# A change to a kernel

A Trainium2 kernel in raw Bass. Each change is traced through the code before it is run; then its result is given, and at the end why.

## The inputs

From the reference program:

~~~python
D_MODEL = 1024
BATCH = 1
SEQ = 1024
DEPTH = 1
GRID_W = 64
CTX_LEN = 256
D_SSD = D_MODEL
SSD_HEADDIM = 64
SSD_HEADS = D_SSD // SSD_HEADDIM
SSD_GROUPS = 4
SSD_HEADS_PER_GROUP = SSD_HEADS // SSD_GROUPS
SSD_STATE = 128
CONV_W = 5
CHUNK = 128
CONV_DIM = D_SSD + 2 * SSD_GROUPS * SSD_STATE
D_FOURIER = D_MODEL // 2
FOURIER_GROUPS = 4
FOURIER_CH = D_FOURIER // FOURIER_GROUPS
D_MIX = D_SSD + D_FOURIER
D_PROJ = D_SSD + CONV_DIM + 2 * SSD_HEADS + D_FOURIER
N_EXPERT_GROUPS = 4
EXPERTS_PER_GROUP = 8
N_EXPERTS = N_EXPERT_GROUPS * EXPERTS_PER_GROUP
TOP_K_INNER = 2
D_EXPERT = D_MODEL // 2
EXPERT_BLOCK = 128
EPS = 1e-6
SSM_WIDTH = D_MODEL // 2
SSM_GROUP_CH = 16
SSM_GROUPS = SSM_WIDTH // SSM_GROUP_CH
SSM_STATE = 64
SGU_WIDTH = D_MODEL // 2
SGU_HEADS = 8
SGU_HEAD_DIM = SGU_WIDTH // SGU_HEADS
SGU_CHUNK = 128
IN_WIDTH = SSM_WIDTH + 2 * SGU_WIDTH
N_GROUPS = 4
N_EXPERTS_2 = N_GROUPS * EXPERTS_PER_GROUP
TOP_K = 2
D_FF_EXPERT = D_MODEL // 2
def setup_inputs(seed=0):
    out = dict(first_inputs(seed))
    for name, value in second_inputs(seed + 1).items():
        if name != "x":
            out[name + "_2"] = value
    return out
def setup_inputs(seed=0):
    import zlib
    import numpy as np
    out = dict(_drawn_inputs(seed))
    spreads = {}
    factors = {}
    for name, (base, spread) in spreads.items():
        noise = np.random.default_rng([zlib.crc32(name.encode()), seed]).standard_normal(out[name].shape)
        drawn = base * np.exp(spread * noise) if base else spread * noise
        out[name] = jnp.asarray(drawn.astype(out[name].dtype))
    for name, factor in factors.items():
        out[name] = (out[name] * factor).astype(out[name].dtype)
    return out
~~~

## The kernel

This version passes the check below. Parts that the changes do not touch are left out, as marked.

~~~python
from contextlib import ExitStack
import concourse.bass as bass
from concourse import mybir
P = 128
D = 1024
SEQ = 1024
T = SEQ // P
J = D // P
N_EXPERTS = 32
SB = 64
PAIR = P + SB
NPAIR = 32
# ... lines 13 to 29 left out
def moe_phase(nc, tag, x_in, mod, norm_w, w_rg, b_rg, w_re, b_re, w_gate, w_up, w_down, final_w, x_out, yrows, pool_dma):
# ... lines 31 to 36 left out
    NE, NG = w_gate.shape[0], w_re.shape[0]
# ... lines 38 to 41 left out
    with ExitStack() as ctx:
        def sb(name, shape, dt=F32):
            return ctx.enter_context(nc.sbuf_tensor(f"{tag}_{name}", shape, dt))
        def sem(name):
            return ctx.enter_context(nc.semaphore(f"{tag}_{name}"))
        X = sb("X", [P, T, D])
        ident = sb("ident", [P, P])
# ... lines 49 to 56 left out
        rstd = sb("rstd", [P, T])
# ... lines 58 to 69 left out
        with ExitStack() as c2:
# ... lines 71 to 74 left out
            RXS = 4
            xs = sb2("xs", [P, RXS, D])
# ... lines 77 to 108 left out
            M2 = sb2("M2", [P, T, NE])
# ... lines 110 to 139 left out
            s_sq = sem("sq")
            s_var = sem("var")
            s_rstd = sem("rstd")
            s_sqrt = sem("sqrt")
            s_xm = sem("xm")
            s_xs = sem("xs")
            s_tr = sem("tr")
# ... lines 147 to 440 left out
        expert_pairs(nc, tag, w_a, w_b, s_wa, s_wb, piece, NE, NF, xr_dram, slot_tok, blk_dram, yrows, ident, s_idx, s_xb, sem, idx_a, idx_b, x_a, x_b, tab, s_tab, mod[5 * D:6 * D])
        with ExitStack() as c2:
# ... lines 443 to 450 left out
            s_sd = sem("sd")
# ... lines 452 to 457 left out
            with nc.Block() as block:
# ... lines 459 to 468 left out
                def _(v):
# ... lines 470 to 475 left out
                    for t in range(T + 1):
# ... lines 477 to 483 left out
                        if t >= 1:
# ... lines 485 to 487 left out
                            v.wait_ge(s_sd, u + 1)
# ... lines 489 to 492 left out
                def _(act):
                    for t in range(T + 1):
                        if t < T:
                            act.wait_ge(s_ga[t % GA], 32 * (t // GA + 1))
                            nc.scalar.activation(ya[:, t, :], ya[:, t, :], ACT.Copy, scale=gate1[:, t:t + 1]).then_inc(s_a, 1)
                        if t >= 1:
# ... lines 499 to 504 left out
                            nc.scalar.activation(rstd[:, u:t], ss[:, u:t], ACT.Sqrt).then_inc(s_sd, 1)
# ... lines 506 to 512 left out
def expert_pairs(nc, tag, w_a, w_b, s_wa, s_wb, piece, NE, NF, xr_dram, slot_tok, blk_dram, yrows, ident, s_idx, s_xb, sem, idx_a, idx_b, x_a, x_b, tab, s_tab, g2):
# ... lines 514 to 739 left out
def mod_phase(nc, rows, w, b, out):
# ... lines 741 to 743 left out
    with ExitStack() as ctx:
# ... lines 745 to 750 left out
        s_c, s_b, s_silu, s_mm, s_row, s_out = (ctx.enter_context(nc.semaphore(f"mod_{k}"))
# ... lines 752 to 793 left out
def mod_tiles(nc, ctx, parts, acc):
# ... lines 795 to 803 left out
    s_z, s_c, s_b, s_silu, s_mm, s_row, s_out = (ctx.enter_context(nc.semaphore(f"mt_{k}"))
# ... lines 805 to 854 left out
H, G, HD, NS, CW = 16, 4, 64, 128, 5
HG = H // G
NC = 256 // P
TT = T + NC
# ... lines 859 to 861 left out
def mixer1_in(nc, x_t, c_t, mod, norm1, w_v, conv_w, conv_b, ssd_norm, dt_bias, a_log, ident, masks, cwb, bT, cT,
# ... lines 863 to 881 left out
    with ExitStack() as ctx:
        def sb(name, shape, dt_=F32):
            return ctx.enter_context(nc.sbuf_tensor(f"xp_{name}", shape, dt_))
        def sem(name):
            return ctx.enter_context(nc.semaphore(f"xp_{name}"))
# ... lines 887 to 895 left out
        ss, rstd = sb("ss", [P, TT]), sb("rstd", [P, TT])
        col = sb("col", [P, 2, 3, J])
        bias, alog = sb("bias", [P, 2 * H]), sb("alog", [P, 2 * H])
# ... lines 899 to 901 left out
        zrow = steps[:, :, :, :].rearrange("p n t h -> p (n t h)")[:, 8 * TT * 2 * H - D:]
        assert 4 * TT * 2 * H >= D
        y_r = yrows.rearrange("(b p) d -> b p d", p=P)
        ZB, ZN = 6, 16 * y_r.shape[0]
# ... lines 906 to 912 stand in the diff
        pt2 = pt[:, :, :].rearrange("p (r a) (b c) -> p r (a b) c", r=2, c=P)
        s_x = [sem(f"x{r}") for r in range(4)]
        s_raw = [sem(f"raw{r}") for r in range(2)]
        s_to = [sem(f"to{r}") for r in range(4)]
# ... lines 917 to 924 stand in the diff
            sem(k) for k in ("db", "de", "da", "dl", "dc", "dv", "at", "ad", "dx"))
        def slot(q):
            return pt[:, q % 4, :]
        with nc.Block() as block:
            @block.gpsimd
            def _(pool):
# ... lines 931 to 933 left out
                for tile, op, sign in ((ident, ALU.is_equal, 1), (LE_, ALU.is_ge, 1), (GT, ALU.is_gt, -1),
                                       (GE, ALU.is_ge, -1), (LT, ALU.is_gt, 1)):
                    nc.gpsimd.affine_select(out=tile[:, :], in_=ONE[:, :], compare_op=op, fill=0.0, base=0,
                                            pattern=[[sign, P]], channel_multiplier=-sign).then_inc(s_mask, 1)
            @block.sync
            def _(sp):
# ... lines 940 to 950 left out
                r0 = 0
                for src in (conv_w.rearrange("k (m p) -> (k m) p", p=P), conv_b.rearrange("(m p) -> m p", p=P),
                            ssd_norm.rearrange("(m p) -> m p", p=P)):
                    sp.dma_start(rows[r0:r0 + src.shape[0], :], src).then_inc(s_cin, 16)
# ... lines 955 to 961 stand in the diff
                            for c, src in enumerate((norm1, mod[k, D:2 * D], mod[k, 0:D])):
                                sp.dma_start(col[:, k, c, :], src.rearrange("(p j) -> p j", j=J)).then_inc(s_par, 16)
                    if t in (1, 2):
                        weights(t - 1)
                sp.dma_start(bias[:, :], dt_bias.rearrange("d h -> (d h)").partition_broadcast(P)).then_inc(s_din, 16)
# ... lines 967 to 981 left out
            def _(pe):
                def tile(t):
                    pe.wait_ge(s_xs, t + 1)
                    if t == 0:
# ... lines 986 to 993 stand in the diff
                    pe.wait_ge(s_lo, n + 1)
                    if n < 2:
                        pe.wait_ge(s_tl, (4, T, TT)[g])
                    if i >= 4:
# ... lines 998 to 1005 left out
                def free(q):
                    if q < 4:
                        pe.wait_ge(s_nev, TT)
                    else:
                        pe.wait_ge(s_te, q - 3)
                def turn(m):
                    pe.wait_ge(s_xc, m + 1)
                    for g, (t0, nt) in enumerate(tgroups):
                        free(3 * m + g)
                        for k in range(nt):
                            a = (t0 + k) * P if t0 < T else C0 + k * P
                            last = nc.tensor.transpose(slot(3 * m + g)[:, k * P:(k + 1) * P], xc[:, m % 2, a:a + P], ident[:, :])
                        last.then_inc(s_tq, 1)
                def steps_turned():
                    pe.wait_ge(s_ev, done[DT])
                    free(Q_DT)
                    for t in range(TT):
                        last = nc.tensor.transpose(slot(Q_DT)[:, t * 2 * H:(t + 1) * 2 * H], dtT[:, t * P:(t + 1) * P],
                                                   ident[0:2 * H, 0:2 * H])
# ... lines 1025 to 1041 left out
                pe.wait_ge(s_mask, 5)
                pe.wait_ge(s_cin, 48)
                nc.tensor.transpose(pt[:, 0, 0:NROW], rows[:, :], ident[0:NROW, 0:NROW]).then_inc(s_ct, 1)
# ... lines 1045 to 1065 left out
            def _(act):
                def high(n):
                    m = columns(n)[1]
                    act.wait_ge(s_raw[n % 2], 16 * (n // 2 + 1))
                    nc.scalar.activation(wh[:, n % 2, :, 0:m], raw[:, n % 2, :, 0:m], ACT.Copy).then_inc(s_hi, 1)
                def drain(n, g):
                    i, (a, w) = at[n, g], PARTS[g]
                    act.wait_ge(s_mm, i + 1)
                    if n < NM:
# ... lines 1075 to 1080 left out
                        nc.scalar.activation(xpad[:, n % 2, o:o + w], acc[:, i % 4, 0:w], ACT.Copy).then_inc(s_ev, 1)
                    elif n == DT:
                        nc.scalar.activation(dtT[:, a:a + w], acc[0:2 * H, i % 4, 0:w], ACT.Copy).then_inc(s_ev, 1)
                    else:
# ... lines 1085 to 1087 left out
                        nc.scalar.activation(ob[:, o % RO, :], acc[:, i % 4, :], ACT.Silu if n < F0 else ACT.Copy).then_inc(s_ev, 1)
# ... lines 1089 to 1091 left out
                def convolved(m):
# ... lines 1093 to 1096 left out
                    if m < NT:
                        nc.scalar.activation(xc[:, m % 2, :], cacc[:, :], ACT.Silu, bias=b).then_inc(s_xc, 1)
                    if 8 <= m < NT:
                        nc.scalar.activation(bT[:, m - 8, :], cacc[:, 0:SEQ], ACT.Silu, bias=b).then_inc(s_ch, 1)
                    if m >= NT:
                        nc.scalar.activation(cT[:, m - NT, :], cacc[:, 0:SEQ], ACT.Silu, bias=b).then_inc(s_xc, 1)
                def step_sizes():
# ... lines 1104 to 1107 left out
                    act.wait_ge(s_zf, ZN)
                    nc.scalar.activation(lg[:, :, :], u[:, :, :], ACT.Ln, bias=1.0).then_inc(s_de, 1)
                def decay_values():
                    act.wait_ge(s_dc, 1)
# ... lines 1112 to 1117 stand in the diff
                        if t > 0:
                            act.wait_ge(s_sq, t)
                        nc.scalar.activation(junk, xin[:, t % 4, :], ACT.Square, accum_out=ss[:, t:t + 1]).then_inc(s_sq, 1)
                    if 0 < t <= TT:
                        v = t - 1
# ... lines 1123 to 1135 stand in the diff
                    drain(n, g)
                    if done[n] == i + 1:
                        if n + 2 < NCH:
                            high(n + 2)
# ... lines 1140 to 1148 left out
            def _(v):
# ... lines 1150 to 1181 left out
                def step_sizes():
                    v.wait_ge(s_din, 32)
                    v.wait_ge(s_tq, Q_DT + 1)
                    nc.vector.tensor_tensor(draw[:, :, :], slot(Q_DT)[:, 0:TT * 2 * H].rearrange("p (t h) -> p t h", h=2 * H),
                                            bc(bias[:, :], TT, 1), ALU.add).then_inc(s_te, 1)
# ... lines 1187 to 1229 left out
                clink = Chain(v, s_col)
                for k in range(2):
                    clink(nc.vector.scalar_tensor_tensor(out=col[:, k, 0, :], in0=col[:, k, 1, :], scalar=1.0,
                                                         in1=col[:, k, 0, :], op0=ALU.add, op1=ALU.mult))
                for t in range(TT + 2):
                    if t < TT:
                        v.wait_ge(s_sq, t + 1)
                        nc.vector.tensor_scalar(ss[:, t:t + 1], ss[:, t:t + 1], 1.0 / D, EPS, ALU.mult, ALU.add).then_inc(s_var, 1)
                        v.wait_ge(s_sd, t + 1)
                        nc.vector.reciprocal(rstd[:, t:t + 1], rstd[:, t:t + 1]).then_inc(s_rstd, 1)
                    if 0 < t <= TT:
# ... lines 1241 to 1247 stand in the diff
                    if t in (3, 4):
                        low(t - 3)
                    if t > 1:
                        b = t - 2
                        v.wait_ge(s_th, b + 1)
                        k = slice(b * P, (b + 1) * P)
                        nc.vector.tensor_tensor(xl[:, :, k], tv[:, b % 2, :, :], xh[:, :, k].bitcast(F32), ALU.subtract).then_inc(s_tl, 1)
                        v.wait_ge(s_tl, b + 1)
# ... lines 1256 to 1268 left out
def ssd_scan(nc, masks, ident, xs_dram, b_dram, bT, cT, eend, etot, acs, lnd, a_dram, d_skip, z_dram, y_dram, ssq):
# ... lines 1270 to 1282 left out
    with ExitStack() as ctx:
# ... lines 1284 to 1287 left out
        def sem(name):
            return ctx.enter_context(nc.semaphore(f"ss_{name}"))
# ... lines 1290 to 1311 left out
        s_in, s_b, s_r, s_e, s_ea, s_sq, s_xe, s_h, s_cbm, s_gm, s_yo, s_y, s_cb, s_o, s_st, s_dg, s_q, s_v, s_qe = (
            sem(k) for k in ("in", "b", "r", "e", "ea", "sq", "xe", "h", "cbm", "gm", "yo", "y", "cb", "o", "st", "dg", "q", "v", "qe"))
# ... lines 1314 to 1316 left out
        with nc.Block() as block:
# ... lines 1318 to 1365 left out
            def _(pe):
# ... lines 1367 to 1405 left out
                def squares(k):
                    n, c = nth[k], jobs[lat[k]][1]
                    pe.wait_ge(s_sq, n + 1)
# ... lines 1409 to 1427 left out
            def _(act):
# ... lines 1429 to 1436 left out
                def states_products(k):
# ... lines 1438 to 1440 left out
                    nc.scalar.activation(cbm[:, :, :], p_cb[:, :, :], ACT.Copy).then_inc(s_cbm, 1)
                def keep(k):
                    act.wait_ge(s_dg, k + 1)
                    nc.scalar.activation(ysb[:, jobs[lat[k]][1], :, :], p_y[:, :, :], ACT.Copy).then_inc(s_y, 1)
                def square(k):
                    n = nth[k]
                    act.wait_ge(s_y, k + 1)
                    nc.scalar.activation(zb[:, n % 2, :, :], yz[:, n % 2, :, :], ACT.Square).then_inc(s_sq, 1)
# ... lines 1449 to 1462 left out
            def _(v):
# ... lines 1464 to 1504 left out
                for k in range(NK):
# ... lines 1506 to 1518 left out
                    if k in nth:
# ... lines 1520 to 1522 left out
                        if n >= 2:
                            v.wait_ge(s_yd[n % 2], 16 * (n // 2))
                            v.wait_ge(s_sq, n - 1)
# ... lines 1526 to 1531 left out
def fourier(nc, f_dram, fh, fl, w_four, dft, rot, mod_parts):
    C = 512
    with ExitStack() as ctx:
# ... lines 1535 to 1538 left out
        def sem(name):
            return ctx.enter_context(nc.semaphore(f"fo_{name}"))
# ... lines 1541 to 1554 left out
        with nc.Block() as block:
# ... lines 1556 to 1595 left out
            def _(act):
                mod_silu(act)
                for t in range(T):
                    act.wait_ge(s_u, t + 1)
                    nc.scalar.activation(ab[:, 0, t, :].rearrange("p (g c) -> p g c", g=G), p_u[:, t % 2, :, 0, :], ACT.Copy).then_inc(s_ev, 1)
                    nc.scalar.activation(ab[:, 1, t, :].rearrange("p (g c) -> p g c", g=G), p_u[:, t % 2, :, 1, :], ACT.Copy,
                                         scale=-1.0).then_inc(s_ev, 1)
                for k2 in range(T):
                    act.wait_ge(s_o, k2 + 1)
                    nc.scalar.activation(fh[:, :, k2::T], p_f[:, k2 % 2, :, :], ACT.Copy).then_inc(s_oe, 1)
# ... lines 1606 to 1657 left out
def split_stream(nc, ctx, tag, units, width, R):
    raw = [ctx.enter_context(nc.sbuf_tensor(f"{tag}_raw{r}", [P, width], F32)) for r in range(R)]
    s_raw = [ctx.enter_context(nc.semaphore(f"{tag}_raw{r}")) for r in range(R)]
    s_hi, s_lo = (ctx.enter_context(nc.semaphore(f"{tag}_{k}")) for k in ("hi", "lo"))
# ... lines 1662 to 1669 left out
    def scalar(act):
        for u, (_, high, _) in enumerate(units):
            act.wait_ge(s_raw[u % R], 16 * (u // R + 1))
            nc.scalar.activation(high, value(u), ACT.Copy).then_inc(s_hi, 1)
# ... lines 1674 to 1678 left out
def mix_out(nc, tag, ph, pl, part, w_parts, x_rows, gate, out_rows, R=2):
    K = ph.shape[1]
    with ExitStack() as ctx:
# ... lines 1682 to 1685 left out
        s_g = ctx.enter_context(nc.semaphore(f"{tag}_sg"))
        s_x = [ctx.enter_context(nc.semaphore(f"{tag}_sx{r}")) for r in range(2)]
        s_mm, s_t, s_y = (ctx.enter_context(nc.semaphore(f"{tag}_{k}")) for k in ("mm", "st", "sy"))
        s_o = [ctx.enter_context(nc.semaphore(f"{tag}_so{r}")) for r in range(2)]
# ... lines 1690 to 1739 left out
def mixer1_out(nc, tag, fh, fl, y_dram, ssq, ncol, w_y, w_f, x_rows, gate, out_rows):
# ... lines 1741 to 1743 left out
    with ExitStack() as ctx:
        def sb(name, shape, dt_=F32):
            return ctx.enter_context(nc.sbuf_tensor(f"{tag}_{name}", shape, dt_))
        def sem(name):
            return ctx.enter_context(nc.semaphore(f"{tag}_{name}"))
# ... lines 1749 to 1756 left out
        s_g, s_sd, s_rs, s_sc, s_hi, s_lo, s_k, s_mm, s_t, s_y = (
            sem(k) for k in ("sg", "sd", "rs", "sc", "hi", "lo", "k", "mm", "st", "sy"))
# ... lines 1759 to 1775 left out
        with nc.Block() as block:
# ... lines 1777 to 1816 left out
            def _(act):
                nc.scalar.activation(ssq[:, :], ssq[:, :], ACT.Sqrt).then_inc(s_sd, 1)
                for u, (what, k, h) in enumerate(units):
                    high, v = split(u)[0], source(u)[1]
                    if what == "w":
                        act.wait_ge(s_raw[u % R], 16 * (u // R + 1))
                        if k < KY:
                            nc.scalar.activation(high, v, ACT.Copy, scale=ncol[:, k:k + 1]).then_inc(s_hi, 1)
                        else:
                            nc.scalar.activation(high, v, ACT.Copy).then_inc(s_hi, 1)
                    else:
# ... lines 1828 to 1830 left out
                        nc.scalar.activation(high, v, ACT.Copy).then_inc(s_hi, 1)
# ... lines 1832 to 1837 left out
            def _(v):
# ... lines 1839 to 1845 left out
                def inverse(h):
                    if h == 0:
                        v.wait_ge(s_sd, 1)
# ... lines 1849 to 1875 left out
def mixer1_phase(nc, x, ctx_in, mod, norm1, w_in, conv_w, conv_b, dt_bias, a_log, d_skip, ssd_norm, w_four, w_out,
# ... lines 1877 to 1885 left out
    with ExitStack() as top:
        ident = top.enter_context(nc.sbuf_tensor("x1_ident", [P, P], F32))
        ssq = top.enter_context(nc.sbuf_tensor("x1_ssq", [P, SEQ], F32))
        cwb = top.enter_context(nc.sbuf_tensor("x1_cwb", [P, (CW + 1) * 16 + J], F32))
        with ExitStack() as mid:
# ... lines 1891 to 1893 left out
            bT, cT = sb("bT", [P, G, SEQ]), sb("cT", [P, G, SEQ])
# ... lines 1895 to 1902 left out
def store(nc, tag, src, dst):
    with nc.semaphore(f"{tag}_s") as s_st:
# ... lines 1905 to 1909 left out
def dft_tables():
# ... lines 1911 to 1913 left out
    scale = 1.0 / np.sqrt(SEQ * P)
# ... lines 1915 to 1923 left out
M2 = W2 // P
# ... lines 1925 to 1931 left out
def merge(nc, ya_dram, yb_dram, gates, w_a, w_b, m_dram):
    with ExitStack() as ctx:
# ... lines 1934 to 1937 left out
        s_g = [ctx.enter_context(nc.semaphore(f"mg_g{r}")) for r in range(4)]
        s_o = [ctx.enter_context(nc.semaphore(f"mg_o{r}")) for r in range(4)]
        s_mm, s_v, s_m = (ctx.enter_context(nc.semaphore(f"mg_{k}")) for k in ("mm", "v", "m"))
# ... lines 1941 to 1950 left out
        split_sync, split_scalar, split_vector, s_lo, _ = split_stream(nc, ctx, "mgs", units, M2 * 512, 3)
        with nc.Block() as block:
# ... lines 1953 to 1961 left out
            def _(pe):
                for i, (m, h) in enumerate(steps):
# ... lines 1964 to 1966 left out
                    for k in range(2):
# ... lines 1968 to 1970 left out
                        for j in range(M2):
                            nc.tensor.matmul(o, wh[:, n, k, j, c], yh[:, k, j, tok], start=(j == 0), stop=False)
                            nc.tensor.matmul(o, wh[:, n, k, j, c], yl[:, k, j, tok], start=False, stop=False)
                            last = nc.tensor.matmul(o, wl[:, n, k, j, c], yh[:, k, j, tok], start=False, stop=(j == M2 - 1))
# ... lines 1975 to 1999 left out
def mixer2_front(nc, h_t, mod, norm1, w_in, w_gate, b_gate, a_re, a_im, b_re, b_im, c_re, c_im, d_skip, log_step,
                 w_glu, b_glu, ln_g, ln_b, sgu_w, sgu_b, ident, ya_dram, yb_dram, gates):
    U0, A0, G0 = M2, 2 * M2, 3 * M2
    L0 = G0 + 2 * D // P
    NCH, NB = L0 + M2, G0 + 2
# ... lines 2005 to 2023 left out
    with ExitStack() as ctx:
        def sb(name, shape, dt_=F32, to=ctx):
            return to.enter_context(nc.sbuf_tensor(f"xq_{name}", shape, dt_))
        def sem(name):
            return ctx.enter_context(nc.semaphore(f"xq_{name}"))
# ... lines 2029 to 2033 left out
        bcol = sb("bcol", [P, 2 * D // P + M2])
# ... lines 2035 to 2041 left out
        pt = ctx.enter_context(nc.psum_tensor("xq_pt", [P, 4, 512], F32))
# ... lines 2043 to 2047 left out
        def rows_of(n):
            return M2 if n >= L0 else J
# ... lines 2050 to 2053 left out
        def high(act, n):
            act.wait_ge(s_raw[n % 2], 16 * (n // 2 + 1))
            k = rows_of(n)
            nc.scalar.activation(wh[:, n % 2, 0:k, :], raw[:, n % 2, 0:k, :], ACT.Copy).then_inc(s_hi, 1)
# ... lines 2058 to 2073 left out
        def gate(act, n, g):
            i, o, m = at[n, g], 2 * (n - G0) + g, n - G0
            act.wait_ge(s_mm, i + 1)
            if o >= RO:
                act.wait_ge(s_o[o % RO], 16 * (o // RO))
            nc.scalar.activation(ob[:, o % RO, :], acc[:, i % 4, :], ACT.Sigmoid, bias=bcol[:, m:m + 1]).then_inc(s_ev, 1)
            act.wait_ge(s_ev, i + 1)
            act.dma_start(gates[m // 8][m % 8][:, g * 512:(g + 1) * 512], ob[:, o % RO, :]).then_inc(s_o[o % RO], 16)
# ... lines 2082 to 2090 stand in the diff
            vv = S[:, 0:4, :].rearrange("p a (b c) -> p (a b) c", c=W2)
            bb, fb = sa("bb", [P, 2, NQ, SC]), sa("fb", [P, 2, NQ, SC])
            rev = sa("rev", [P, 2, TC, NQ])
            vch, uch = sa("vch", [P, M2, SEQ]), sa("uch", [P, M2, SEQ])
# ... lines 2095 to 2097 left out
            bsb = sa("bsb", [P, M2, P])
            tmp = sa("tmp", [P, 2, M2, P])
            stat, ag, sd = sa("stat", [P, T, 6]), sa("ag", [P, T, 2]), sa("sd", [P, T])
            tril, ones = sa("tril", [P, P]), sa("ones", [P, P])
            zero = bsb[:, :, 0:(TC - 1) * SC]
            brow, rows = tmp[0:NR, 1, 0, :], tmp[0:NQ, 0, 0:3, :]
            ls = sa("ls", [NQ, 2])
            ss, rstd, col = sa("ss", [P, T]), sa("rstd", [P, T]), sa("col", [P, 3, J])
            par = sa("par", [P, 3, NQ])
            v_ = {n: sa(n, [P, NQ]) for n in ("lr", "dtv", "m", "th", "k", "r", "ra", "sn", "cs", "den", "nr", "t1", "t2", "fr", "fi")}
            s_x = [sem(f"x{r}") for r in range(NX)]
# ... lines 2109 to 2116 stand in the diff
                sem(k) for k in ("pt", "td", "ta", "ag", "lsd", "ln", "lv", "mx", "yb"))
            Q_W, Q_C, Q_V, Q_X = 0, 2, 3, 3 + T
            pt2 = pt[:, :, :].rearrange("p (r a) (b c) -> p r (a b) c", r=2, c=P)
            def free(pe, q):
                if q < 4:
                    pe.wait_ge(s_nev, T)
# ... lines 2123 to 2128 left out
            with nc.Block() as block:
                @block.gpsimd
                def _(pool):
# ... lines 2132 to 2134 left out
                    for tile, op, sign in ((ident, ALU.is_equal, 1), (tril, ALU.is_ge, -1)):
                        nc.gpsimd.affine_select(out=tile[:, :], in_=ones[:, :], compare_op=op, fill=0.0, base=0,
                                                pattern=[[sign, P]], channel_multiplier=-sign).then_inc(s_mask, 1)
# ... lines 2138 to 2140 left out
                def _(sp):
                    sp.dma_start(xin[:, 0, :], h_t[0]).then_inc(s_x[0], 16)
                    sp.dma_start(ls[:, :], log_step.rearrange("(q r) -> q r", r=2)).then_inc(s_in, 16)
                    sp.dma_start(rows[:, 0, :], a_re.rearrange("(q r) n -> q (r n)", r=2)).then_inc(s_in, 16)
                    sp.dma_start(rows[:, 1, :], a_im.rearrange("(q r) n -> q (r n)", r=2)).then_inc(s_in, 16)
                    sp.dma_start(brow[0:2 * D // P, :], b_gate.rearrange("(m p) -> m p", p=P)).then_inc(s_cin, 16)
                    sp.dma_start(brow[2 * D // P:NR, :], b_glu.rearrange("(m p) -> m p", p=P)).then_inc(s_cin, 16)
                    for c, src in enumerate((norm1, mod[D:2 * D], mod[0:D])):
# ... lines 2149 to 2155 stand in the diff
                    weights(sp, 2)
                    sp.dma_start(ws[:, :, :], sgu_w.rearrange("h t s -> t h s")).then_inc(s_w, 16)
                    sp.dma_start(lg[:, :], ln_g.partition_broadcast(P)).then_inc(s_l, 16)
                    sp.dma_start(lb[:, :], ln_b.partition_broadcast(P)).then_inc(s_l, 16)
                    sp.wait_ge(s_one, 2)
                    sp.dma_start(g_dram.rearrange("j (b a) x -> (j b) a x", a=M2)[:, :, 0:(TC - 1) * SC], zero).then_inc(s_zf, 16)
# ... lines 2162 to 2168 left out
                    sp.wait_ge(s_tl, T)
# ... lines 2170 to 2179 left out
                def _(pe):
                    def tile(t):
                        pe.wait_ge(s_xs, t + 1)
                        if t == 0:
# ... lines 2184 to 2191 stand in the diff
                            pe.wait_ge(s_tl, 4 * (g + 1))
                        product(pe, n, g, xh, xl)
                    def mix_weights():
                        pe.wait_ge(s_wm, 1)
                        for a in range(2):
                            free(pe, Q_W + a)
                            for h in range(4):
                                last = nc.tensor.transpose(slot(Q_W + a)[:, h * P:(h + 1) * P], ws[:, 4 * a + h, :], ident[:, :])
                            last.then_inc(s_pt, 1)
                    def c_turned():
                        pe.wait_ge(s_c, 64)
                        free(pe, Q_C)
                        for k in range(2):
                            for q in range(NQ):
                                last = nc.tensor.transpose(slot(Q_C)[:, (k * NQ + q) * SC:(k * NQ + q + 1) * SC], crow[:, k, q, :],
                                                           ident[0:SC, 0:SC])
                        last.then_inc(s_pt, 1)
                    def v_turned():
                        pe.wait_ge(s_ev, done[U0 - 1])
                        for t in range(T):
                            free(pe, Q_V + t)
                            for m in range(M2):
                                last = nc.tensor.transpose(slot(Q_V + t)[:, m * P:(m + 1) * P], vch[:, m, t * P:(t + 1) * P], ident[:, :])
                            last.then_inc(s_pt, 1)
                    def mixed(c):
                        pe.wait_ge(s_ln, c + 1)
                        free(pe, Q_X + c)
                        for m in range(M2):
# ... lines 2220 to 2224 left out
                    pe.wait_ge(s_mask, 2)
                    pe.wait_ge(s_cin, 32)
                    nc.tensor.transpose(pt[:, 0, 0:NR], brow, ident[0:NR, 0:NR]).then_inc(s_ct, 1)
                    pe.wait_ge(s_ls, 1)
                    for k in range(3):
                        last = nc.tensor.transpose(pt[:, 1, k * NQ:(k + 1) * NQ], rows[:, k, :], ident[0:NQ, 0:NQ])
# ... lines 2231 to 2254 left out
                def _(act):
                    def drain(n, g):
# ... lines 2257 to 2265 left out
                        else:
                            m = n - A0
                            if m >= 2 and g == 0:
                                act.wait_ge(s_z[m % 2], 16)
                            nc.scalar.activation(zob[:, m % 2, :, g * 64:(g + 1) * 64], acc[:, i % 4, :].rearrange("p (c t) -> p t c", t=TC),
                                                 ACT.Copy).then_inc(s_ev, 1)
# ... lines 2272 to 2277 stand in the diff
                            if t > 0:
                                act.wait_ge(s_sq, t)
                            nc.scalar.activation(junk, xin[:, t % NX, :], ACT.Square, accum_out=ss[:, t:t + 1]).then_inc(s_sq, 1)
                        if 0 < t <= T:
                            u = t - 1
# ... lines 2283 to 2295 stand in the diff
                        drain(n, g)
                        if done[n] == i + 1:
                            high(act, n + 2)
                            if n == 0:
# ... lines 2300 to 2306 left out
                            if n == A0 - 1:
                                act.wait_ge(s_cd, 1)
                                for t in range(T):
                                    act.wait_ge(s_pt, Q_V + t + 1)
                                    nc.scalar.activation(vv[:, t, :], slot(Q_V + t), ACT.Copy).then_inc(s_ta, 1)
                            if n == A0:
                                act.wait_ge(s_ag, 1)
                                nc.scalar.activation(sd[:, :], sd[:, :], ACT.Sqrt).then_inc(s_lsd, 1)
                    for r in range(2):
                        act.wait_ge(s_z[r], 16 * (M2 // 2))
                @block.vector
                def _(v):
# ... lines 2319 to 2335 left out
                    def discretized():
# ... lines 2337 to 2342 left out
                        tt(g("th"), li, g("dtv"), ALU.mult)
                        ts(g("k"), g("th"), 1.0 / TWO_PI, ALU.mult)
                        ts(g("k"), g("k"), ROUND, ALU.add)
                        ts(g("k"), g("k"), -ROUND, ALU.add)
                        stt(g("r"), g("k"), -CW1, g("th"), ALU.mult, ALU.add)
# ... lines 2348 to 2406 left out
                    def normalized():
# ... lines 2408 to 2413 left out
                        nc.vector.tensor_scalar(sd[:, :], ag[:, :, 1], LN_EPS, None, ALU.add).then_inc(s_ag, 1)
                        v.wait_ge(s_lsd, 1)
                        ln(nc.vector.reciprocal(sd[:, :], sd[:, :]))
                        v.wait_ge(s_l, 32)
                        for t in range(T):
                            ln(nc.vector.tensor_scalar(vv[:, t, :], vv[:, t, :], ag[:, t, 0:1], sd[:, t:t + 1], ALU.subtract, ALU.mult))
                            ln(nc.vector.tensor_tensor(vv[:, t, :], vv[:, t, :], lg[:, :], ALU.mult))
                            nc.vector.tensor_tensor(vv[:, t, :], vv[:, t, :], lb[:, :], ALU.add).then_inc(s_ln, 1)
                    def gated(c):
# ... lines 2423 to 2426 left out
                        nc.vector.tensor_tensor(tmp[:, c % 2, :, :], slot(Q_X + c).rearrange("p (m t) -> p m t", m=M2), bsb[:, :, :],
# ... lines 2428 to 2433 left out
                    nc.vector.tensor_copy(bcol[:, :], pt[:, 0, 0:NR]).then_inc(s_cw, 1)
# ... lines 2435 to 2439 left out
                    nc.vector.scalar_tensor_tensor(out=col[:, 0, :], in0=col[:, 1, :], scalar=1.0, in1=col[:, 0, :],
                                                   op0=ALU.add, op1=ALU.mult).then_inc(s_col, 1)
                    v.wait_ge(s_col, 1)
                    for t in range(T + 2):
                        if t < T:
                            v.wait_ge(s_sq, t + 1)
                            nc.vector.tensor_scalar(ss[:, t:t + 1], ss[:, t:t + 1], 1.0 / D, EPS, ALU.mult, ALU.add).then_inc(s_var, 1)
                            v.wait_ge(s_sd, t + 1)
                            nc.vector.reciprocal(rstd[:, t:t + 1], rstd[:, t:t + 1]).then_inc(s_rstd, 1)
# ... lines 2449 to 2455 stand in the diff
                        if t > 1:
                            b = t - 2
                            v.wait_ge(s_th, b + 1)
                            k = slice(b * P, (b + 1) * P)
                            nc.vector.tensor_tensor(xl[:, :, k], tv[:, b % 2, :, :], xh[:, :, k].bitcast(F32), ALU.subtract).then_inc(s_tl, 1)
                            v.wait_ge(s_tl, b + 1)
# ... lines 2462 to 2468 left out
        with ExitStack() as st:
# ... lines 2470 to 2475 left out
            yl, yh = sa("yl", [P, M2, SEQ], F32R), sa("yh", [P, M2, SEQ], F32R)
# ... lines 2477 to 2479 left out
            yT = Z[:, 2:4].rearrange("p a q c -> p (a q c)").rearrange("p (m n) -> p m n", m=M2)
# ... lines 2481 to 2488 left out
            s_ys = [sem(f"ys{m}") for m in range(M2)]
            s_yt = [sem(f"yt{m}") for m in range(M2)]
# ... lines 2491 to 2508 left out
            with nc.Block() as block:
# ... lines 2510 to 2514 left out
                def _(sp):
# ... lines 2516 to 2529 left out
                    for m in range(M2):
                        sp.wait_ge(s_ya, 2 * (m + 1))
                        sp.dma_start(ya_dram[:, m, :], yo[:, m % 2, :]).then_inc(s_yo[m % 2], 16)
                    for r in range(2):
                        sp.wait_ge(s_yo[r], 16 * (M2 // 2))
                @block.tensor
                def _(pe):
                    def turned(i):
                        u = ("T", i)
                        free(pe, u)
                        for k in range(4):
                            last = nc.tensor.transpose(slot(qof[u])[:, k * P:(k + 1) * P], (wre, wim)[k % 2][:, 2 * i + k // 2, :, :], ident[:, :])
# ... lines 2542 to 2576 left out
                    for i, (n, g) in enumerate(order[done[NB - 1]:]):
                        if n == L0 and g == 0:
                            pe.wait_ge(s_yl, M2)
                        product(pe, n, g, xh if n < L0 else yh, xl if n < L0 else yl)
                        if i == 0:
                            pe.wait_ge(s_dx, 1)
                            nc.tensor.transpose(slot(0)[:, 0:SG], dexp[:, :, :].rearrange("g t h -> g (t h)"), ident[0:SG, 0:SG]).then_inc(s_pb, 1)
# ... lines 2584 to 2594 left out
                def _(act):
                    def evict_turned(i):
# ... lines 2597 to 2599 left out
                        nc.scalar.activation(bt[:, i % 4, :, :, :], slot(qof["T", i]).rearrange("p (a k n) -> p a k n", a=2, k=2),
                                             ACT.Copy).then_inc(s_ba, 1)
                    def evict_inputs(i):
# ... lines 2603 to 2605 left out
                        nc.scalar.activation(z_im[:, 2 * i:2 * i + 2, :], o[:, :, 1, :], ACT.Copy).then_inc(s_ba, 1)
# ... lines 2607 to 2619 left out
                    def y_high(m):
# ... lines 2621 to 2623 left out
                        nc.scalar.activation(yh[:, m, :], yT[:, m, :], ACT.Copy).then_inc(s_yh, 1)
                    for i, (n, g) in enumerate(order[done[NB - 1]:]):
                        if n < L0:
                            gate(act, n, g)
                        else:
# ... lines 2629 to 2636 left out
                            nc.scalar.activation(ob[:, o % RO, :], acc[:, j % 4, :], ACT.Sigmoid, bias=bcol[:, b:b + 1]).then_inc(s_ev, 1)
# ... lines 2638 to 2645 left out
                        if i == NS2 // 2 + 1:
                            act.wait_ge(s_pb, qof["G", 0] + 1)
                            nc.scalar.activation(gs[:, :], slot(qof["G", 0]), ACT.Copy).then_inc(s_ba, 1)
# ... lines 2649 to 2750 left out
def mixer2_phase(nc, h_in, mod, norm1, w_in, w_gate, b_gate, a_re, a_im, b_re, b_im, c_re, c_im, d_skip, log_step,
# ... lines 2752 to 2757 left out
    with ExitStack() as top:
        with nc.sbuf_tensor("x2_ident", [P, P], F32) as ident:
# ... lines 2760 to 2814 left out
~~~

## The check

Each version is built for the chip and then run in the instruction-level simulator with its race detector on. The run must end, and the outputs must be finite and agree with the reference within bounds. A version can fail by a data race, a semaphore race, a deadlock, NaN or inf, wrong values, a read of memory that it has not written, or a refusal by the build. The simulator fills memory that was never written with NaN and refuses most reads of bytes that still belong to an earlier tile.

## Change 1, to the kernel above

~~~diff
--- before.py
+++ after.py
@@ -906,7 +906,7 @@
         s_zr, s_zf = sem("zr"), sem("zf")
         aT = sb("aT", [3 * H, T, P])
         xin = bT
-        xs, tv = cT[:, 0:2, :], cT[:, 2:4, :].rearrange("p r (j c) -> p r j c", j=J)
+        dgr, tv = cT[:, 0, 0:2 * P].rearrange("p (r c) -> p r c", r=2), cT[:, 2:4, :].rearrange("p r (j c) -> p r j c", j=J)
         junk = ob[:, 0:2, :].rearrange("p a b -> p (a b)")
         pt = ctx.enter_context(nc.psum_tensor("xp_pt", [P, 4, 512], F32))
         acc = ctx.enter_context(nc.psum_tensor("xp_acc", [P, 4, 512], F32))
@@ -917,8 +917,8 @@
         s_o = [sem(f"o{r}") for r in range(RO)]
         s_one, s_mask, s_cin, s_ct, s_cw, s_par, s_col, s_din = (
             sem(k) for k in ("one", "mask", "cin", "ct", "cw", "par", "col", "din"))
-        s_sq, s_var, s_sd, s_rstd, s_xs, s_tr, s_nev, s_th, s_tl = (
-            sem(k) for k in ("sq", "var", "sd", "rstd", "xs", "tr", "nev", "th", "tl"))
+        s_sq, s_var, s_sd, s_rstd, s_xs, s_tr, s_nev, s_nea, s_th, s_tl = (
+            sem(k) for k in ("sq", "var", "sd", "rstd", "xs", "tr", "nev", "nea", "th", "tl"))
         s_hi, s_lo, s_mm, s_ev, s_pad, s_cv, s_ch, s_xc, s_tq, s_te, s_link = (
             sem(k) for k in ("hi", "lo", "mm", "ev", "pad", "cv", "ch", "xc", "tq", "te", "link"))
         s_db, s_de, s_da, s_dl, s_dc, s_dv, s_at, s_ad, s_dx = (
@@ -955,7 +955,7 @@
                     r0 += src.shape[0]
                 for t in range(TT):
                     if t >= 4:
-                        sp.wait_ge(s_xs, t - 3)
+                        sp.wait_ge(s_tr, t - 3)
                     sp.dma_start(xin[:, t % 4, :], x_t[t] if t < T else c_t[t - T]).then_inc(s_x[t % 4], 16)
                     if t == 0:
                         for k in range(2):
@@ -986,8 +986,9 @@
                         pe.wait_ge(s_cw, 1)
                     if t >= 2:
                         pe.wait_ge(s_nev, t - 1)
+                        pe.wait_ge(s_nea, t - 1)
                     for j in range(J):
-                        last = nc.tensor.transpose(pt2[:, t % 2, j, :], xs[:, t % 2, j::J], ident[:, :])
+                        last = nc.tensor.matmul(pt2[:, t % 2, j, :], xin[:, t % 4, j::J], dgr[:, t % 2, :], start=True, stop=True)
                     last.then_inc(s_tr, 1)
                 def product(n, g):
                     i, (a, w), m = at[n, g], PARTS[g], columns(n)[1]
@@ -1112,6 +1113,7 @@
                     nc.scalar.activation(lnd[:, :, :], draw[:, :, :], ACT.Ln).then_inc(s_dx, 1)
                     nc.scalar.activation(eend[:, :, :], eend[:, :, :], ACT.Exp).then_inc(s_dx, 1)
                     nc.scalar.activation(etot[:, :, :], etot[:, :, :], ACT.Exp).then_inc(s_dx, 1)
+                act.wait_ge(s_mask, 1)
                 for t in range(TT + 2):
                     if t < TT:
                         act.wait_ge(s_x[t % 4], 16 * (t // 4 + 1))
@@ -1123,13 +1125,23 @@
                         act.wait_ge(s_rstd, v + 1)
                         if v >= 2:
                             act.wait_ge(s_tr, v - 1)
-                        nc.scalar.activation(xs[:, v % 2, :], xin[:, v % 4, :], ACT.Copy, scale=rstd[:, v:v + 1]).then_inc(s_xs, 1)
+                        nc.scalar.activation(dgr[:, v % 2, :], ident[:, :], ACT.Copy, scale=rstd[:, v:v + 1]).then_inc(s_xs, 1)
                     if t < TT:
                         act.wait_ge(s_var, t + 1)
                         nc.scalar.activation(rstd[:, t:t + 1], ss[:, t:t + 1], ACT.Sqrt).then_inc(s_sd, 1)
                     if t in (2, 3):
                         high(t - 2)
                     if t > 1:
+                        k = int(t - 2 >= T)
+                        if t == 2:
+                            act.wait_ge(s_col, 2)
+                        if t >= 4:
+                            act.wait_ge(s_tl, t - 3)
+                        act.wait_ge(s_tr, t - 1)
+                        for j in range(J // 2, J):
+                            last = nc.scalar.activation(tv[:, t % 2, j, :], pt2[:, t % 2, j, :], ACT.Identity, scale=col[:, k, 0, j:j + 1], bias=col[:, k, 2, j:j + 1])
+                        last.then_inc(s_nea, 1)
+                        act.wait_ge(s_nea, t - 1)
                         act.wait_ge(s_nev, t - 1)
                         nc.scalar.activation(xh[:, :, (t - 2) * P:(t - 1) * P], tv[:, t % 2, :, :], ACT.Copy).then_inc(s_th, 1)
                 for i, (n, g) in enumerate(order):
@@ -1241,7 +1253,7 @@
                         b = t - 1
                         k = int(b >= T)
                         v.wait_ge(s_tr, b + 1)
-                        for j in range(J):
+                        for j in range(J // 2):
                             last = nc.vector.tensor_scalar(tv[:, b % 2, j, :], pt2[:, b % 2, j, :], col[:, k, 0, j:j + 1],
                                                            col[:, k, 2, j:j + 1], ALU.mult, ALU.add)
                         last.then_inc(s_nev, 1)
@@ -2082,9 +2094,9 @@
         with ExitStack() as st:
             def sa(name, shape, dt_=F32):
                 return sb(name, shape, dt_, st)
-            NX, NR = 3, 2 * D // P + M2
+            NX, NR = 4, 2 * D // P + M2
             S = sa("S", [P, 8, D])
-            xin, xs = S[:, 0:3, :], S[:, 3:5, :]
+            xin, dgr = S[:, 0:4, :], S[:, 4, 0:2 * P].rearrange("p (r c) -> p r c", r=2)
             tv, junk = S[:, 5:7, :].rearrange("p r (j c) -> p r j c", j=J), S[:, 7, :]
             w1, w2 = (S[:, 2 * k:2 * k + 2, :].rearrange("p a (b c d) -> p (a b) c d", c=TC, d=SC) for k in range(2))
             crow = S[0:SC, 4:8, :].rearrange("p (k a) (b c) -> p k (a b) c", k=2, c=P)
@@ -2109,8 +2121,8 @@
             s_z = [sem(f"z{r}") for r in range(2)]
             s_one, s_mask, s_zf, s_cin, s_ct, s_cw, s_in, s_ls, s_pp, s_par, s_col = (
                 sem(k) for k in ("one", "mask", "zf", "cin", "ct", "cw", "in", "ls", "pp", "par", "col"))
-            s_sq, s_var, s_sd, s_rstd, s_xs, s_tr, s_nev, s_th, s_tl = (
-                sem(k) for k in ("sq", "var", "sd", "rstd", "xs", "tr", "nev", "th", "tl"))
+            s_sq, s_var, s_sd, s_rstd, s_xs, s_tr, s_nev, s_nea, s_th, s_tl = (
+                sem(k) for k in ("sq", "var", "sd", "rstd", "xs", "tr", "nev", "nea", "th", "tl"))
             s_w, s_l, s_bs, s_b, s_c, s_wm, s_cv, s_ca, s_cx, s_cd = (
                 sem(k) for k in ("w", "l", "bs", "b", "c", "wm", "cv", "ca", "cx", "cd"))
             s_pt, s_td, s_ta, s_ag, s_lsd, s_ln, s_lv, s_mx, s_yb = (
@@ -2149,7 +2161,7 @@
                         sp.dma_start(col[:, c, :], src.rearrange("(p j) -> p j", j=J)).then_inc(s_par, 16)
                     for t in range(1, T):
                         if t >= NX:
-                            sp.wait_ge(s_xs, t - NX + 1)
+                            sp.wait_ge(s_tr, t - NX + 1)
                         sp.dma_start(xin[:, t % NX, :], h_t[t]).then_inc(s_x[t % NX], 16)
                         if t in (1, 2):
                             weights(sp, t - 1)
@@ -2184,8 +2196,9 @@
                             pe.wait_ge(s_cw, 2)
                         if t >= 2:
                             pe.wait_ge(s_nev, t - 1)
+                            pe.wait_ge(s_nea, t - 1)
                         for j in range(J):
-                            last = nc.tensor.transpose(pt2[:, t % 2, j, :], xs[:, t % 2, j::J], ident[:, :])
+                            last = nc.tensor.matmul(pt2[:, t % 2, j, :], xin[:, t % NX, j::J], dgr[:, t % 2, :], start=True, stop=True)
                         last.then_inc(s_tr, 1)
                     def projected(n, g):
                         if n < 2:
@@ -2272,6 +2285,7 @@
                             if g == 1:
                                 act.wait_ge(s_ev, i + 1)
                                 act.dma_start(za_dram[m * P:(m + 1) * P, :, :], zob[:, m % 2, :, :]).then_inc(s_z[m % 2], 16)
+                    act.wait_ge(s_mask, 1)
                     for t in range(T + 2):
                         if t < T:
                             act.wait_ge(s_x[t % NX], 16 * (t // NX + 1))
@@ -2283,13 +2297,22 @@
                             act.wait_ge(s_rstd, u + 1)
                             if u >= 2:
                                 act.wait_ge(s_tr, u - 1)
-                            nc.scalar.activation(xs[:, u % 2, :], xin[:, u % NX, :], ACT.Copy, scale=rstd[:, u:u + 1]).then_inc(s_xs, 1)
+                            nc.scalar.activation(dgr[:, u % 2, :], ident[:, :], ACT.Copy, scale=rstd[:, u:u + 1]).then_inc(s_xs, 1)
                         if t < T:
                             act.wait_ge(s_var, t + 1)
                             nc.scalar.activation(rstd[:, t:t + 1], ss[:, t:t + 1], ACT.Sqrt).then_inc(s_sd, 1)
                         if t in (2, 3):
                             high(act, t - 2)
                         if t > 1:
+                            if t == 2:
+                                act.wait_ge(s_col, 1)
+                            if t >= 4:
+                                act.wait_ge(s_tl, t - 3)
+                            act.wait_ge(s_tr, t - 1)
+                            for j in range(J // 2, J):
+                                last = nc.scalar.activation(tv[:, t % 2, j, :], pt2[:, t % 2, j, :], ACT.Identity, scale=col[:, 0, j:j + 1], bias=col[:, 2, j:j + 1])
+                            last.then_inc(s_nea, 1)
+                            act.wait_ge(s_nea, t - 1)
                             act.wait_ge(s_nev, t - 1)
                             nc.scalar.activation(xh[:, :, (t - 2) * P:(t - 1) * P], tv[:, t % 2, :, :], ACT.Copy).then_inc(s_th, 1)
                     for i, (n, g) in enumerate(order[0:done[NB - 1]]):
@@ -2449,7 +2472,7 @@
                         if 0 < t <= T:
                             b = t - 1
                             v.wait_ge(s_tr, b + 1)
-                            for j in range(J):
+                            for j in range(J // 2):
                                 last = nc.vector.tensor_scalar(tv[:, b % 2, j, :], pt2[:, b % 2, j, :], col[:, 0, j:j + 1],
                                                                col[:, 2, j:j + 1], ALU.mult, ALU.add)
                             last.then_inc(s_nev, 1)
~~~

### Trace

1. The hunks in order.
 - Mixer1 views: `xs` (cT rows 0-1) goes, and `dgr` = cT row 0, columns 0-255, seen as [P,2,128]. `tv` stays on cT rows 2-3.
 - A new semaphore `s_nea`.
 - SP: reuse of an `xin` slot now waits `s_tr`, not `s_xs`.
 - PE `tile`: an extra `s_nea` wait, and transpose becomes matmul of `xin` by `dgr` into `pt2`.
 - ACT: a wait `s_mask` 1, `dgr` written from `ident` times `rstd`, and a new eviction of j=4..7 with `s_col`, `s_tl`, `s_tr` and `s_nea` waits.
 - Vector: evicts only j=0..3.
 - Mixer2: the same changes, with NX 3 to 4, `xin` = S[0:4] and `dgr` in S[4].

2. Does the matmul give the same numbers? The Trainium skill, in "TensorE: Matmul & The Clock Gate", says a matmul computes lhsT.T @ rhs. lhsT = `xin[:, t % 4, j::J]` is [128 tokens, 128 channels], and rhs is diag(rstd) over tokens. The output [channel, token] = x[token, channel]·rstd[token], the value the transpose of scaled `xs` gave. The output width of 128 fp32 fits a bank. Each matmul has start and stop, and nothing accumulates across j, so clearing has_written bits four times per bank harms no sum. Off-diagonal terms are 0 times finite loaded data. Both operands are in SBUF with 128 partitions.

3. Are all of `dgr` and `ident` written before use? `dgr[:, v % 2, :]` is written whole, 128 columns, from `ident`. The pool loop writes `ident` first in both mixers and each select increments `s_mask`, so 1 means ident. All of these increments come from one engine in order. PE waits `s_xs` t+1 before reading `dgr`. Closed.

4. Reuse of `dgr`: for v=2, ACT waits `s_tr` 1, which is tile 0 finished, and slot 0 is free. For v=9 it waits 8, tile 7, slot 1. Correct in mixer2 too (u=7 waits 6, tile 5).

5. Reuse of `xin`, mixer1. SP at t=4 waits `s_tr` 1, tile 0 done on PE. ACT also read slot 0 in Square. The chain is Square(0), `s_sq`, vector `s_var`/`s_rstd`, ACT `s_xs`, PE, `s_tr`, so it is covered. At t=9 SP waits 6, tile 5, slot 1. PE's read of loaded bytes is covered through ACT's `s_x` wait before its `s_xs` increment. Mixer2 with NX=4: t=4 waits `s_tr` 1, t=7 waits 4 (tile 3, slot 3). `s_x` has NX entries.

6. Regions in S: `xin` 0-3, `dgr` 4, `tv` 5-6, `junk` 7, all disjoint. `crow` covers rows 4-7 and `vv` rows 0-3. SP shows `sp.wait_ge(s_tl, T)` in the later part of its stream, and `c_turned` has its own wait `s_c` 64. `vv` is written by ACT at n = A0-1, long after the products that wait `s_tl` 8. The exact guard on `w1`, `w2` is left out. They covered `xin` and part of `xs` before and now cover only `xin`.

7. PSUM banks. `pt2` splits [4,512] into r=2, so (r, j) sits in bank 2r + j//4. The vector engine reads j=0..3 in bank 2r and ACT reads j=4..7 in bank 2r+1. The skill's page "PSUM — Partial Sum Buffer" makes any two engines on one bank and quadrant a collision, reads included. Tile 2: vector bank 0, ACT bank 1. If vector is already on tile 3 it is in bank 2. PE writing tile 4 (banks 0, 1) waits `s_nev` 3 and `s_nea` 3, which are tile 2 evicted by both. The split falls exactly on the bank edge, so no pair meets.

8. `tv` ordering. ACT at t=2 writes tile 0 half into slot 0 and at t=3 tile 1 into slot 1, with no previous user. At t=4 it waits `s_tl` 1: tile 0's low part done. At t=11 it waits 8: tile 7, slot 1. Vector writes tile b in iteration b+1, after its own `s_tl` b-1 wait in iteration b, and that subtraction followed `s_th` b-1. The `xh` copy reads both halves after `s_nea` t-1 and `s_nev` t-1. The vector subtraction reads ACT's half after `s_th`. All closed.

9. Parameters: ACT waits `s_col` 2 in mixer1, and two `clink` calls run on `Chain(v, s_col)`. The Chain body is left out, but its two operations match 2. Mixer2's single increment matches 1. `col[:, k, 2]` arrives by DMA, and vector's parameter wait (left out) precedes its use in the passing code. k = int(t-2 >= T) is 1 for tiles 8, 9, the same as vector's. Identity with scale and bias gives x·scale + bias, as mult then add does, and the operands are [P,1].

10. Deadlock? ACT iteration t needs `s_tr` t-1, tile t-2. That tile needs `s_xs` t-1 (ACT iteration t-1) and `s_nev`, `s_nea` t-3 (earlier). ACT iteration t already needed `s_nev` t-1, which itself needs `s_tr` t-1. `s_var` t+1 needs vector to finish iteration t-1, that is `s_tr` t-1 and `s_th` t-2. `s_tl` t-3 needs vector iteration t-2 and `s_th` t-3. At t=2: `s_tr` 1, no `s_tl`. At t=9 (mixer2's last): `s_tr` 8, `s_tl` 6, `s_nev` 8. SP's t=4 load waits tile 0, needed by nothing earlier than ACT iteration 4. Every edge points backward.

11. `free(q)` for q<4 still waits only `s_nev`. Can PE overwrite bank 1 or 3 while ACT reads it? Vector's count T does not include ACT's last halves: at `s_nev` 8 only `s_th` 6 has been seen. In mixer1 `turn(0)` also waits `s_xc` 1, and `steps_turned` waits `s_ev` done[DT]. ACT increments both after its tile loop, so its reads are past. In mixer2 `c_turned` waits `s_c` 64 and `v_turned` waits `s_ev` done[U0-1], also later than the loop. `mix_weights` writes banks 0 and 1 after `s_wm` 1. Who raises `s_wm` and where it is called are left out. A product with g=1 waits `s_tl` 8, which implies `s_th` 8 and `s_nea` 8, so any call after the first such product is covered. The printed lines show no call before it.

12. Space: no tensor is added, and `dgr` is smaller than the `xs` it replaces. Semaphores grow by one in mixer1 (`s_nea`) and by two in mixer2 (`s_nea` and a fourth `s_x`).

13. Weighing. The riskiest new access is ACT's read of PSUM banks 1 and 3 beside the vector reads and the later PE writes. In the loop it closes by `pe.wait_ge(s_nea, t - 1)` and the j//4 bank split. After the loop it closes through `s_xc`, `s_ev` and `s_tl`. The remaining doubt is the unseen placement of `mix_weights`. The forecast is a pass.

Verdict before the run: it passes the check (chance of passing: 82 in 100).

### Result

The version passed the check. It also gave the right result on a Trainium2 chip.

## Why change 1 passed

A near version failed with a data race:

~~~text
RaceCondition: Single-core race (core 0)
WRITE(x1_cT) without proper synchronization with prior op READ(x1_cT) which is DVE instruction #76, but this WRITE is only synchronized with DVE instructions through #75.
Prior Instruction I-3280 : DVE TensorTensor wait:S[xp_th]>=8 out=[dt.float32r@xp_xl_set+896:[[10240, 128], [1280, 8], [1, 128]]] in=[dt.float32@x1_cT_set+3072:[[4096, 128], [1, 1024]], dt.float32@xp_xh_set+896:[[10240, 128], [1280, 8], [1, 128]]] op=AluOpType.subtract  update:S[xp_tl]++1
[cut]
~~~

From that version to this one:

~~~diff
--- before.py
+++ after.py
@@ -1136,4 +1136,6 @@
                         if t == 2:
                             act.wait_ge(s_col, 2)
+                        if t >= 4:
+                            act.wait_ge(s_tl, t - 3)
                         act.wait_ge(s_tr, t - 1)
                         for j in range(J // 2, J):
@@ -2305,4 +2307,6 @@
                             if t == 2:
                                 act.wait_ge(s_col, 1)
+                            if t >= 4:
+                                act.wait_ge(s_tl, t - 3)
                             act.wait_ge(s_tr, t - 1)
                             for j in range(J // 2, J):
~~~

The place most easily broken is reuse of the two `tv` slots. ACT now writes j=4..7 of a slot that the vector engine's `xl` subtraction reads. The rule, from the code and the message: a second engine's write must be ordered after the last reader has finished, here by a wait on a semaphore count that proves it. `if t >= 4: act.wait_ge(s_tl, t - 3)` does that.

The near version lacks it. Its message names the reader: `xl` offset 896 is tile 7, `wait:S[xp_th]>=8`, and `cT` offset 3072 is slot 1. The writer is not printed. It is likely ACT's half of tile 9 at t=11. There ACT has passed `s_nev` 9 at t=10, but vector raises that in iteration 9 before subtracting tile 7. `s_tr` 10 brings only `s_nev` 8. The message says the same: synchronized through #75, not #76. With the line, t=11 waits `s_tl` 8, which is that subtraction.

Earlier trips were covered by `s_var`: by t=10, `s_var` 10 from vector iteration 9 proves tile 6 subtracted. No such wait exists at t=11, since `if t < TT` ends. Before the change vector alone wrote `tv`, in order after its own `v.wait_ge(s_tl, b + 1)`. In mixer2, by the same count, t=9 would be open against tile 5 (not run).

The trace in hindsight. Step 8 decided it: at t=11 ACT waits `s_tl` 8, tile 7, slot 1, exactly the read in the message. Step 13 ranked the PSUM read as riskiest, while the near version failed on `tv`, which step 8 had closed. Steps 6, 9 and 11 rest partly on left-out lines, among them the guard on `w1` and `w2`, the body of `Chain`, vector's parameter wait, and the placement of `convolved`, `mix_weights` and the load of `crow`. The pass settles those doubts for the simulator's checks, and the chip run gave the right result. Step 11's worry that `free` waits only `s_nev` did not become a fault.

To carry over. When a second engine starts writing part of a double-buffered scratch that one engine used to write in order, check its wait on the last reader for each slot, above all on the last trips, where waits guarded by `if t < TT` stop.
